# A change to a kernel

A Trainium2 kernel in raw Bass. Each change is traced through the code before it is run; then its result is given, and at the end why.

## The inputs

From the reference program:

~~~python
D_MODEL = 1024
BATCH = 1
SEQ = 512
DEPTH = 2
N_MIXERS = 2
N_HGRN_LAYERS = (DEPTH + 1) // 2
N_ATTN_LAYERS = DEPTH // 2
HGRN_EXPAND = 128
HGRN_HEADS = D_MODEL // HGRN_EXPAND
HGRN_KEY_DIM = HGRN_EXPAND
HGRN_VAL_DIM = D_MODEL // HGRN_HEADS
HGRN_QK_WIDTH = HGRN_HEADS * HGRN_KEY_DIM
HGRN_V_WIDTH = HGRN_HEADS * HGRN_VAL_DIM
HGRN_IN_WIDTH = 2 * HGRN_QK_WIDTH + 2 * HGRN_V_WIDTH
HGRN_CHUNK = 64
ATTN_HEAD_DIM = 128
DILATED_GROUPS = ((128, 1), (512, 4), (2048, 16))
HEADS_PER_GROUP = 4
N_GROUPS = len(DILATED_GROUPS)
ATTN_HEADS = HEADS_PER_GROUP * N_GROUPS
ATTN_WIDTH = ATTN_HEADS * ATTN_HEAD_DIM
ROPE_THETA = 10000.0
D_FF = ((8 * D_MODEL // 3 + 255) // 256) * 256
NORM_EPS = 1e-6
DEPTH_2 = 1
D_RNN = D_MODEL
RG_HEADS = 4
RG_BLOCK = D_RNN // RG_HEADS
RG_C = 8.0
CONV4_WIDTH = 4
D_CONV = D_MODEL
CONV3_WIDTH = 3
D_FF_2 = ((8 * D_MODEL + 3 * 256 - 1) // (3 * 256)) * 256
PLE_DIM = 256
EPS = 1e-6
W_IN = sum(IN_SPLITS)
_drawn_inputs = setup_inputs
def setup_inputs(seed=0):
    out = dict(first_inputs(seed))
    for name, value in second_inputs(seed + 1).items():
        if name != "x":
            out[name + "_2"] = value
    return out
def setup_inputs(seed=0):
    import zlib
    import numpy as np
    out = dict(_drawn_inputs(seed))
    spreads = {}
    factors = {'hgrn_out_norm': 3.08,
     'b_rg_r_2': 61.482,
     'b_rg_i_2': 32.893,
     'g_ple_2': 7.301,
     'norm_ffn': 3.586,
     'attn_w_qkv': 3.229,
     'attn_w_out': 3.226}
    for name, (base, spread) in spreads.items():
        noise = np.random.default_rng([zlib.crc32(name.encode()), seed]).standard_normal(out[name].shape)
        drawn = base * np.exp(spread * noise) if base else spread * noise
        out[name] = __import__('jax').numpy.asarray(drawn.astype(out[name].dtype))
    for name, factor in factors.items():
        out[name] = (out[name] * factor).astype(out[name].dtype)
    return out
~~~

## The kernel

This version passes the check below. Parts that the changes do not touch are left out, as marked.

~~~python
from contextlib import ExitStack
import itertools
import numpy as np
import concourse.bass as bass
from concourse import mybir
F32 = mybir.dt.float32
F32R = mybir.dt.float32r
U8 = mybir.dt.uint8
ALU = mybir.AluOpType
ACT = mybir.ActivationFunctionType
AX_X = mybir.AxisListType.X
P = 128
S = 512
# ... lines 14 to 17 left out
TT = S // P
HG = 8
AH = 12
GH = 4
# ... lines 22 to 25 left out
CUT = 32
# ... lines 27 to 71 left out
PAN = panel_plan()
# ... lines 73 to 91 left out
class Chain:
    def __init__(self, eng, sem):
        self.eng, self.sem, self.base, self.k, self.i, self.per = eng, sem, 0, 0, None, 0
    def now(self):
        return self.base + self.k if self.i is None else self.per * self.i + (self.base + self.k)
    def step(self, ins):
        ins.then_inc(self.sem, 1)
        self.k += 1
    def settle(self):
        self.eng.wait_ge(self.sem, self.now())
    def link(self, ins):
        self.step(ins)
        self.settle()
# ... lines 105 to 114 left out
def build(nc, wall, x_t, p_t, vecs_d, ident_d, cs_d, lmask_d, amask_d, sel_d, out_t):
    with ExitStack() as ctx:
        UNIT = 4 * S
        def sb(name, shape, dt=F32):
            return ctx.enter_context(nc.sbuf_tensor(name, shape, dt))
        def sem(name):
            return ctx.enter_context(nc.semaphore(name))
# ... lines 122 to 132 left out
        rstd = sb("rstd", [P, S])
        rcol = sb("rcol", [P, 2 * TT])
        ones_r = sb("ones_r", [P, P], F32R)
        ones = ones_r[:].bitcast(F32)
        ident = sb("ident", [P, P])
# ... lines 138 to 142 left out
        amask = sb("amask", [P, 4, P])
        region["sel"] = (nc.sbuf_base + 31) // 32 * 32
        sel = sb("sel", [P, GH, P])
        mst = sb("mst", [P, AH, TT])
# ... lines 147 to 154 left out
        def place(name, where, unit, shape, dt=F32):
            return nc.alloc_sbuf_tensor_at(name, shape, dt, offset=region[where] + int(unit * UNIT))
# ... lines 157 to 176 left out
        aqk = place("aqk", "a", 0, [P, 2 * AH, S])
        av = place("av", "a", 24, [P, 3, TT, S])
        o_raw = place("o_raw", "a", 0, [P, AH, S])
        ao_hi = place("ao_hi", "a", 12, [P, AH, S], F32R)
        ao_lo = place("ao_lo", "a", 24, [P, AH, S], F32R)
# ... lines 182 to 187 stand in the diff
        erow = place("erow", "a", 12, [GH, 3, S])
        fac = place("fac", "a", 36, [P, 3, S], F32R)
        trow = place("trow", "a", 39, [GH, S])
        x4 = place("x4", "a", 0, [P, KC, S])
        x4_hi = place("x4_hi", "a", 8, [P, KC, S], F32R)
# ... lines 193 to 203 left out
        sum_hi = [place(f"sum_hi{a}", where, 0, [P, S], F32R) for a, where in enumerate(("sq", "un"))]
        sum_lo = [place(f"sum_lo{a}", where, 1, [P, S], F32R) for a, where in enumerate(("sq", "un"))]
        p_hi = place("p_hi", "ssq2", 0, [P, 2, S], F32R)
        p_lo = place("p_lo", "un", 0, [P, 2, S], F32R)
        PB = [ctx.enter_context(nc.psum_tensor(f"bank{i}", [P, S], F32)) for i in range(8)]
        MS = PB[4]
# ... lines 210 to 223 left out
        group_free = sem("group_free")
# ... lines 225 to 227 left out
        dve_chain = sem("dve_chain")
# ... lines 229 to 236 left out
        columns_scaled = sem("columns_scaled")
# ... lines 238 to 281 left out
        rot_ready = sem("rot_ready")
        v_ready = sem("v_ready")
        qk_ready = sem("qk_ready")
        s_done = sem("s_done")
        max_ready = sem("max_ready")
# ... lines 287 to 292 stand in the diff
        sums_ready = sem("sums_ready")
        lrows_done = sem("lrows_done")
        lrow_ready = sem("lrow_ready")
        row_diff = sem("row_diff")
        row_exp = sem("row_exp")
        fac_made = sem("fac_made")
# ... lines 299 to 333 left out
        def wait_apart(eng, s, value):
            eng.wait_ge(s, value)
            eng.sem_inc(waits_apart, 1)
# ... lines 337 to 379 left out
        def score_bank(hd):
            return PB[5] if hd < GH else PB[5 + hd % 2]
        def turn_bank(hd):
            return PB[7] if hd < GH or hd % 2 == 0 else MS
        def weigh_bank(hd):
            return PB[7] if hd < GH else PB[(4, 5, 6, 7, 2, 3, 2, 3)[hd - GH]]
        def factor_bank(hd):
            return PB[(5, 6, 7, 4)[hd % 4]]
        def scores_of(hd):
            return s_ab[0 if hd < GH else hd % 2]
        def turned_scores(hd):
# ... lines 391 to 405 stand in the diff
            return (PB[6], PB[7]) if (g, t) == (0, 2) else (PB[0], PB[1]) if (g, t) == (0, 3) else pair(GRP[f"a{g}"] + t)
        def rg_banks(q):
            return [PB[n] for n in ((4, 5), (6, 7), (0, 1), (2, 3))[q]]
        def tokens(t):
            return slice(t * S // 2, (t + 1) * S // 2)
        def part_bank(t, c):
            return PB[5 + c] if t else pair(GRP["gate"] + 3)[c]
        def sum_bank(t):
            return PB[7] if t else MS
        def ple_banks(q):
            return (PB[5], PB[6]) if q == 2 else pair(GRP["ple"] + q)
        def rx_banks(t):
            return [PB[n] for n in ((0, 1), (2, 3), (6, 7), (4, 5))[t]]
        block = ctx.enter_context(nc.Block())
        @block.sync
        def _(sp):
            def load_panels(a, b):
                n = (b - a) // 2
                with sp.Fori(0, n) as i:
                    for s in range(2):
                        sp.wait_ge(lo_ready, i * 2 + (a + s - 1))
                        sp.dma_start(raw[:, (a + s) % 2, :], wall[i * 2 + (a + s)]).then_inc(raw_loaded[(a + s) % 2], 16)
                if (b - a) % 2:
                    sp.wait_ge(lo_ready, b - 2)
                    sp.dma_start(raw[:, (b - 1) % 2, :], wall[b - 1]).then_inc(raw_loaded[(b - 1) % 2], 16)
# ... lines 431 to 436 left out
            sp.dma_start(h[:, 0, :], x_v[:, 0, :]).then_inc(x0_loaded, 16)
            first_weights(0)
            sp.dma_start(h[:, 1, :], x_v[:, 1, :]).then_inc(x_loaded[0], 16)
            first_weights(1)
            for j in range(1, KC // 2):
                sp.dma_start(h[:, 2 * j:2 * j + 2, :], x_v[:, 2 * j:2 * j + 2, :]).then_inc(x_loaded[j], 16)
                first_weights(j + 1)
            for n in range(2, 4):
                sp.dma_start(raw[:, n % 2, :], wall[MIX[n]]).then_inc(raw_loaded[n % 2], 16)
            sp.dma_start(ident[:], ident_d).then_inc(const_loaded, 16)
            sp.dma_start(amask[:], amask_d).then_inc(const_loaded, 16)
            sp.dma_start(lmask_f[:], lmask_d).then_inc(const_loaded, 16)
            sp.wait_ge(consts_ready, 2)
            for a in (0, FAC_LO):
                sp.dma_start(sel[a:a + GH, :, :], sel_d).then_inc(const_loaded, 16)
            for n in range(4, HOUT):
                sp.wait_ge(lo_ready, n - 1)
                sp.dma_start(raw[:, n % 2, :], wall[MIX[n]]).then_inc(raw_loaded[n % 2], 16)
# ... lines 455 to 461 stand in the diff
            for p in range(PAN["ple"], PAN["end"]):
                at = PAN["end"] - 1 if p == PAN["ple"] else p - 1
                sp.wait_ge(lo_ready, p - 1)
                sp.dma_start(raw[:, p % 2, :], wall[at]).then_inc(raw_loaded[p % 2], 16)
            out_v = out_t.rearrange("(k p) s -> p k s", p=P)
            stores = ((0, 0, 2), (0, 2, 4), (0, 6, 8), (0, 4, 6), (1, 0, 2), (1, 2, 4), (1, 6, 8), (1, 4, 6))
            for t, a, b in stores:
                if a < OUT_SPLIT:
                    sp.wait_ge(out_ready, OUT_SPLIT * t + b)
                else:
                    sp.wait_ge(out_ready_pool, (KC - OUT_SPLIT) * (t + 1))
                sp.dma_start(out_v[:, a:b, tokens(t)], h[:, a:b, tokens(t)]).then_inc(out_stored, 16)
            sp.wait_ge(out_stored, 16 * len(stores))
        @block.gpsimd
        def _(pool):
# ... lines 477 to 500 left out
            def out_pieces(p, a, b):
# ... lines 502 to 508 left out
                if b == 4:
                    pool.wait_ge(out_lo, 4 * (p - HOUT) + 4)
                    pool.sem_inc(lo_ready, 1)
# ... lines 512 to 528 left out
            for n, (a, b) in enumerate(FIRST_PIECES):
                for p in range(2):
                    pool.wait_ge(first_hi, 2 * n + p + 1)
                    c = slice(a * HALF, b * HALF)
                    nc.gpsimd.tensor_tensor(first_wlo[p][:, c], first_raw[p][:, c], first_whi[p][:, c].bitcast(F32),
                                            ALU.subtract).then_inc(first_lo, 1)
            pool.wait_ge(first_lo, 2 * len(FIRST_PIECES))
            pool.sem_inc(lo_ready, 2)
# ... lines 537 to 566 left out
            for t in range(2):
# ... lines 568 to 570 left out
                for j in range(OUT_SPLIT, KC):
                    x = h[:, j, tokens(t)]
                    nc.gpsimd.tensor_tensor(x, x, rstd[:, tokens(t)], ALU.mult).then_inc(out_ready_pool, 1)
        @block.scalar
        def _(act):
            ch = Chain(act, act_chain)
            def af(out, in_, func, **k):
                return nc.scalar.activation(out, in_, func, **k)
            def conv(p, i=None, step=2):
# ... lines 580 to 584 left out
                else:
                    act.wait_ge(raw_loaded[s], i * (8 * step) + 16 * (p // 2))
                    act.wait_ge(panel_done, i * step + (p - 1))
                af(w_hi[:, s, :], raw[:, s, :], ACT.Copy).then_inc(hi_ready, 1)
# ... lines 589 to 600 left out
            def upper(m, j):
# ... lines 602 to 608 left out
                af(u_hi[:, j, :], h[:, j, :], ACT.Copy, scale=gain_of(m, j)).then_inc(uhi_ready, 1)
            def upper_sums(m):
                for a in range(2 if m == TWIN else 1):
                    act.wait_ge(sum_added, SQ0[m] + (2 * KC - 1 + a if m == TWIN else KC))
                    af(sum_hi[a][:], (ssq2 if a else ssq)[:], ACT.Copy).then_inc(sum_upper, 1)
            def norm_scale(m):
                act.wait_ge(ms_ready, m + 1)
                if m == TWIN:
                    ch.link(af(rstd2[:], MS[:], ACT.Ln, bias=eps[:, 0:1], scale=1.0 / DM))
                    af(rstd2[:], rstd2[:], ACT.Exp, scale=-0.5).then_inc(r4_ready, 1)
                    act.wait_ge(t5_ready, 1)
                    ch.link(af(rstd[:], sq[:, 0, :], ACT.Ln, bias=eps[:, 0:1], scale=1.0 / DM))
                    af(rstd[:], rstd[:], ACT.Exp, scale=-0.5).then_inc(r5_ready, 1)
                    return
                ch.step(af(rstd[:], MS[:], ACT.Ln, bias=eps[:, 0:1], scale=1.0 / DM))
                if m == 0:
                    ch.step(af(rcol[:, 0:TT], PB[5][:, 0:TT], ACT.Ln, bias=eps[:, 0:1], scale=1.0 / DM))
                ch.settle()
                af(rstd[:], rstd[:], ACT.Exp, scale=-0.5).then_inc(rstd_ready, 1)
                if m == 0:
# ... lines 629 to 638 stand in the diff
                        conv(p0 + per * q + t + 2)
                    if ahead and q < 2:
                        conv(p0 + per * (q + 1) + 1)
                    for j in (2 * q, 2 * q + 1):
                        upper(m, j)
# ... lines 644 to 680 left out
            act.sem_inc(hi_ready, 2)
# ... lines 682 to 701 left out
            def by_tokens(p0, g, n_th, col, tile):
                conv(p0 + 2)
                for t in range(TT):
# ... lines 705 to 709 left out
                    if t % 2:
                        ins.then_inc(group_free, 1)
# ... lines 712 to 742 left out
            def head_upper(hd):
                act.wait_ge(o_made, hd - (HG - 2) + 1)
                af(o_hi[:, hd, :], root_bank(hd)[:], ACT.Copy).then_inc(ohi_made, 1)
# ... lines 746 to 772 left out
            head_upper(HG - 2)
            head_upper(HG - 1)
            residual(PAN["hgrn_out"], 1, 1, ahead=True)
            ffn(0, 1)
            def exps(hd):
# ... lines 778 to 784 stand in the diff
                        ins = af(s_ab[1][:, n, :], s_ab[1][:, n, :], ACT.Exp, bias=cols[:, r + 1, n:n + 1],
                                 scale=ATT_SCALE, accum_out=cols[:, r + 3, n:n + 1])
                ins.then_inc(p_ready, 1)
            def turned(hd):
                act.wait_ge(pt_done, hd + 1)
                if hd < GH:
                    af(pt_b[:, 1:TT, :], MS[:, P:S].rearrange("p (n c) -> p n c", c=P), ACT.Copy)
                af(turned_scores(hd), turn_bank(hd)[:].rearrange("p (n c) -> p n c", c=P), ACT.Copy)\
                    .then_inc(pt_ready, 1)
            def halves(g, t):
                for c in range(2):
                    bank = qk_banks(g, t)[c]
                    act.wait_ge(qk_ready, 4 * g + t)
                    af(rot[0:64, c, :], bank[64:128, :], ACT.Copy)
                    af(rot[64:128, c, :], bank[0:64, :], ACT.Copy).then_inc(rot_ready, 1)
            def values(g, c):
                if c < TT - 1:
                    act.wait_ge(tok_done, (TT - 1) * (2 + g) + c + 1)
                else:
                    act.wait_ge(panel_done, (PAN["a0"] + 4, PAN["v1"], PAN["v2"])[g] + 2)
                k = (TT if g else 0) + c
# ... lines 806 to 819 stand in the diff
                af(ao_hi[:, hd, :], factor_bank(hd)[:], ACT.Copy).then_inc(aohi_ready, 1)
            for t in range(4):
                act.wait_ge(panel_done, PAN["a0"] + t + 1)
                if t == 0:
                    conv(PAN["a0"] + t + 2)
                    norm_scale(2)
                halves(0, t)
                if t:
                    conv(PAN["a0"] + t + 2)
                if t == 3:
                    column_scale()
            conv(PAN["a0"] + 6)
            for c in range(TT):
                values(0, c)
            conv(PAN["a0"] + 7)
            for g in (1, 2):
                for t in range(4):
                    p, hd = PAN[f"a{g}"] + t, 4 * (g - 1) + t
                    act.wait_ge(panel_done, p + 1)
                    if hd:
                        turned(hd - 1)
                    halves(g, t)
                    conv(p + 2)
                    exps(hd)
            conv(PAN["v1"] + 2)
            turned(7)
# ... lines 846 to 854 stand in the diff
            exps(10)
# ... lines 856 to 863 stand in the diff
            act.wait_ge(fac_zeroed, 1)
            for g in range(3):
                act.wait_ge(fac_made, g + 1)
                af(fac[0:GH, g, :], erow[:, g, :], ACT.Copy).then_inc(fac_upper, 1)
            values(2, 0)
# ... lines 869 to 888 left out
            for t in range(4):
# ... lines 890 to 896 left out
                for j in (2 * t, 2 * t + 1):
                    act.wait_ge(x4_made, j + 1)
                    af(x4_hi[:, j, :], x4[:, j, :], ACT.Copy).then_inc(x4_upper, 1)
# ... lines 900 to 902 left out
            act.wait_ge(group_free, GRP["rg"] + 2)
            for s in range(2):
                for q in range(4):
# ... lines 906 to 917 left out
                    if s == 0:
                        ins.then_inc(group_free, 1)
                    else:
                        act.wait_ge(ig_ready, 2 * q + 2)
                        act.sem_inc(group_free, 1)
# ... lines 923 to 944 left out
            for j in range(KC):
# ... lines 946 to 954 left out
                af(m_hi[:, j, :], un[:, s, :], ACT.Copy, scale=0.5).then_inc(mhi_ready, 1)
            residual(PAN["rg_out"], 1, 5)
            ffn(2, 5)
            for q in range(4):
# ... lines 959 to 962 left out
                for c in range(2):
                    ins = af(side[:, 2 * q + c, :], ple_banks(q)[c][:], ACT.Copy)
                    if q == 0 and c == 0:
                        act.wait_ge(group_free, GRP["ple"] + 2)
                ins.then_inc(group_free, 1)
# ... lines 968 to 990 left out
            def last_factor(t):
                af(sum_bank(t)[:, tokens(t)], rstd[:, tokens(t)], ACT.Exp, scale=-0.5).then_inc(rstd_ready, 1)
            def last_factor_out(t):
                act.wait_ge(rstd_ready, 8 + t)
                af(rstd[:, tokens(t)], rstd[:, tokens(t)], ACT.Exp, scale=-0.5).then_inc(rstd_out, 1)
# ... lines 996 to 1014 left out
        def _(dve):
            ch = Chain(dve, dve_chain)
            tt, ts, stt = nc.vector.tensor_tensor, nc.vector.tensor_scalar, nc.vector.scalar_tensor_tensor
            cp = nc.vector.tensor_copy
            def lower(m, j):
                dve.wait_ge(uhi_ready, KC * m + j + 1)
                stt(u_lo[:, j, :], h[:, j, :], vec(GAIN[m] + (KC if m == TWIN else 0), j), u_hi[:, j, :].bitcast(F32),
                    ALU.mult, ALU.subtract).then_inc(u_ready, 1)
# ... lines 1023 to 1033 left out
            def residual(p0, g0, per, r, m):
                for q in range(4):
                    dve.wait_ge(panel_done, p0 + per * (q + 1))
                    for c in range(2):
                        j = 2 * q + c
                        tt(h[:, j, :], h[:, j, :], pair(g0 + q)[c][:], ALU.add).then_inc(h_ready, 1)
                    dve.wait_ge(h_ready, KC * r + 2 * q + 2)
                    dve.sem_inc(group_free, 1)
# ... lines 1042 to 1051 left out
            def scaled_pair(g, tiles, ready, before):
                for c in range(2):
                    tt(tiles[c], pair(g)[c][:], rstd[:], ALU.mult).then_inc(ready, 1)
                dve.wait_ge(ready, before + 2)
                dve.sem_inc(group_free, 1)
            def ffn(f, r, m):
                dve.wait_ge(rstd_ready, m + 1)
                with dve.Fori(0, FT // 2) as i:
                    ch.enter(i, 4)
                    for s in range(2):
                        g = GRP[f"up{f}"] + s
                        dve.wait_ge(panel_done, i * 2 + (PAN[f"up{f}"] + s + 1))
                        tt(sq[:, s, :], pair(g)[0][:], rstd[:], ALU.mult).then_inc(sgin_ready, 1)
                        tt(un[:, s, :], pair(g)[1][:], rstd[:], ALU.mult).then_inc(group_free, 1)
                        dve.wait_ge(group_free, i * 2 + (g + 3))
# ... lines 1067 to 1069 left out
                        tt(act_lo[:, i * 2 + s, :], un[:, s, :], act_hi[:, i * 2 + s, :].bitcast(F32),
                           ALU.subtract).then_inc(act_ready, 1)
                ch.leave(FT // 2)
                if f == 2:
                    dve.wait_ge(p_loaded, 16)
                    ch.link(cp(p_hi[:], un[:]))
                    tt(p_lo[:], un[:], p_hi[:].bitcast(F32), ALU.subtract).then_inc(pf_ready, 1)
                residual(PAN[f"down{f}"], GRP[f"down{f}"], 3, r, m + 1)
            dve.wait_ge(vecs_loaded, 16)
            def first_sums(j):
                total = PB[6][:]
                dve.wait_ge(sq_ready, j + 1)
                if j == 1:
                    tt(total, first_sq[:, 0, :], first_sq[:, 1, :], ALU.add).then_inc(sum_added, 2)
                elif j:
                    dve.wait_ge(sum_added, j)
                    tt(total if j < KC - 1 else ssq[:], total, first_sq[:, j, :], ALU.add).then_inc(sum_added, 1)
# ... lines 1087 to 1111 left out
            def both_scaled(n, t, ready, before):
# ... lines 1113 to 1116 left out
                dve.sem_inc(group_free, 1)
# ... lines 1118 to 1129 left out
            def keys(p):
# ... lines 1131 to 1133 left out
                ts(key[p % 2][:], forget[:], -1.0, 1.0, ALU.mult, ALU.add).then_inc(key_ready, 1)
# ... lines 1135 to 1155 left out
            def take_products(p, a):
                n = 2 * STEPS * p + a
                dve.wait_ge(lev_done, n + 1)
                bank = PB[5 + a][:].rearrange("p (n c) -> p n c", c=P)
                s3 = scores[(2 * p + a) % 4][:].rearrange("p (n c) -> p n c", c=P)
                own = lmask[:, len(LEVELS):len(LEVELS) + 1, :].to_broadcast([P, TT, P])
                nc.vector.copy_predicated(s3, own, bank).then_inc(lev_free, 1)
            def take_level(p, l):
# ... lines 1164 to 1166 left out
                bank = level_bank(l)[:].rearrange("p (a n c) -> p a n c", a=2 * TT, c=span_of(l))
                nc.vector.copy_predicated(later_half(scores_of_pair[p % 2][:], l), level_mask(l), bank)\
                    .then_inc(lev_free, 2)
            def chunk_states(hd):
                bank, to = tail_bank(hd), states_of(hd)
# ... lines 1172 to 1188 left out
            def head_normed(hd):
# ... lines 1190 to 1194 left out
                tt(o_lo[:, hd, :], out, o_hi[:, hd, :].bitcast(F32), ALU.subtract).then_inc(oh_ready, 1)
# ... lines 1196 to 1200 left out
            def last_lower(hd):
                dve.wait_ge(ohi_made, hd - (HG - 2) + 1)
                tt(o_lo[:, hd, :], root_bank(hd)[:], o_hi[:, hd, :].bitcast(F32), ALU.subtract).then_inc(oh_ready, 1)
# ... lines 1204 to 1228 left out
            cp(lmask[:], lmask_f[:]).then_inc(masks_ready, 1)
# ... lines 1230 to 1233 left out
            cp(sel_r[:], sel[:]).then_inc(sel_ready, 1)
# ... lines 1235 to 1274 left out
            def rotate(g, t):
                for c in range(2):
                    j = (t // 2) * AH + GH * g + 2 * (t % 2) + c
                    dve.wait_ge(rot_ready, 2 * (4 * g + t) + c + 1)
                    bank = qk_banks(g, t)[c][:]
                    ch.step(tt(bank, bank, cs[:, 0, :], ALU.mult))
                    ch.link(tt(rot[:, c, :], rot[:, c, :], cs[:, 1, :], ALU.mult))
                    if g:
                        ins = tt(by_tile(aqk[:, j, :]), by_four(bank), by_four(rot[:, c, :]), ALU.add)
                    else:
                        ins = tt(aqk[:, j, :], bank, rot[:, c, :], ALU.add)
                ins.then_inc(qk_ready, 1)
                dve.wait_ge(qk_ready, 4 * g + t + 1)
                dve.sem_inc(group_free, 1)
            def spread(k, n=TT):
# ... lines 1290 to 1304 stand in the diff
                ch.settle()
                ts(cols[:, r + 1, :], mst[:, hd, :], -ATT_SCALE, None, ALU.mult).then_inc(max_ready, 1)
            def head_sums(hd):
                r = 4 * (hd % 2)
                dve.wait_ge(p_ready, hd + 1)
                if hd < GH:
# ... lines 1311 to 1320 stand in the diff
                ins = tt(cs[:, a, :], cs[:, a, :], rstd[:], ALU.mult)
            ch.link(ins)
            for t in range(4):
                rotate(0, t)
            for g in (1, 2):
                for t in range(4):
# ... lines 1327 to 1329 left out
                        head_sums(hd - 1)
                    maxima(hd)
                    if 0 < hd <= GH:
                        attended(hd - 1)
            nc.vector.memset(fac[:].bitcast(F32), 0.0).then_inc(fac_zeroed, 1)
# ... lines 1335 to 1350 stand in the diff
            ch.settle()
            dve.sem_inc(sums_ready, 1)
# ... lines 1353 to 1359 stand in the diff
            ch.link(nc.vector.reciprocal(trow[:], trow[:]))
            for g in range(3):
# ... lines 1362 to 1367 stand in the diff
                    .then_inc(fac_ready, 1)
            def weighted(hd):
                dve.wait_ge(fac_done, hd + 1)
                dve.wait_ge(oraw_ready, hd + 1)
                bank = factor_bank(hd)[:]
                tt(bank, o_raw[:, hd, :], bank, ALU.mult).then_inc(prod_ready, 1)
            for first in (0, 6):
                weighted(first)
                for hd in range(first, first + 6):
# ... lines 1377 to 1379 left out
                    tt(ao_lo[:, hd, :], factor_bank(hd)[:], ao_hi[:, hd, :].bitcast(F32), ALU.subtract)\
                        .then_inc(ao_ready, 1)
            residual(PAN["attn_out"], GRP["attn_out"], 2, 2, 3)
# ... lines 1383 to 1385 left out
            tt(sq[:, 0, :], sq[:, 0, :], PB[5][:], ALU.mult).then_inc(t5_ready, 1)
            dve.wait_ge(r5_ready, 1)
            ch.link(tt(rstd[:], rstd[:], rstd2[:], ALU.mult))
            dve.sem_inc(rstd_ready, 1)
            def rx_scale(t):
                dve.wait_ge(panel_done, PAN["rx"] + t + 1)
                for c in range(2):
                    b = rx_banks(t)[c][:]
                    tt(b, b, rstd[:], ALU.mult).then_inc(rx_scaled, 1)
            def rx_taps(t):
# ... lines 1396 to 1410 left out
                if t < 2:
                    dve.sem_inc(group_free, 1 if t else 3)
            def x4_lower(t):
                for j in (2 * t, 2 * t + 1):
                    dve.wait_ge(x4_upper, j + 1)
                    tt(x4_lo[:, j, :], x4[:, j, :], x4_hi[:, j, :].bitcast(F32), ALU.subtract).then_inc(x4_ready, 1)
# ... lines 1417 to 1423 left out
            for j in range(KC):
# ... lines 1425 to 1433 left out
                stt(cc[:, j, 1:S], b[:, 0:S - 1], vec(w + KC, 0), cc[:, j, 1:S], ALU.mult, ALU.add)\
                    .then_inc(group_free, 1)
# ... lines 1436 to 1445 left out
            for j in range(KC):
                s, g = j % 2, GRP["bg"] + j
                dve.wait_ge(decay_ready, 3 * j + 3)
                stt(m2[:, j, :], asq[:, s, :], 1.0, sq[:, s, :], ALU.add, ALU.mult).then_inc(m2_ready, 1)
                dve.wait_ge(panel_done, PAN["bg"] + j + 1)
                tt(un[:, s, :], pair(g)[1][:], rstd[:], ALU.mult).then_inc(bin_ready, 1)
                tt(gel[:, s, :], pair(g)[0][:], rstd[:], ALU.mult).then_inc(group_free, 1)
                if j >= 4:
                    scan(j - 4)
                dve.wait_ge(group_free, g + 3)
# ... lines 1456 to 1458 left out
            for j in range(KC):
                s, g = j % 2, GRP["yg"] + j
                dve.wait_ge(panel_done, PAN["yg"] + j + 1)
                tt(sq[:, s, :], pair(g)[0][:], rstd[:], ALU.mult).then_inc(yin_ready, 1)
                tt(un[:, s, :], pair(g)[1][:], rstd[:], ALU.mult).then_inc(yin_ready, 1)
                dve.wait_ge(yin_ready, 2 * j + 2)
                dve.sem_inc(group_free, 1)
# ... lines 1466 to 1470 left out
                tt(un[:, s, :], un[:, s, :], cc[:, j, :], ALU.add).then_inc(merged_ready, 1)
# ... lines 1472 to 1477 left out
            def gated(j, n, cut):
# ... lines 1479 to 1481 left out
                stt(h[:, j, cut], x, 0.5, h[:, j, cut], ALU.mult, ALU.add).then_inc(h_ready, 1)
# ... lines 1483 to 1486 left out
            for q in range(3):
                g = GRP["gate"] + q
                dve.wait_ge(panel_done, PAN["gate"] + q + 1)
                for c in range(2):
                    tt(sgate[:, 2 * q + c, :], pair(g)[c][:], rstd[:], ALU.mult).then_inc(pin_ready, 1)
                dve.wait_ge(pin_ready, 2 * q + 2)
                if q == 0:
                    dve.wait_ge(group_free, GRP["gate"] + 2)
                dve.sem_inc(group_free, 1)
# ... lines 1496 to 1535 left out
        def _(pe):
            def mm(out, lhsT, rhs, start=True, stop=True):
                return nc.tensor.matmul(out, lhsT, rhs, start=start, stop=stop, skip_group_check=True)
            def at(c, i, step):
                return c if i is None else i * step + c
            def panel(p, g, x_hi, x_lo, i=None, pstep=2, gstep=2, ks=tuple(range(KC)), first=True, last=True,
# ... lines 1542 to 1548 left out
                elif first:
                    pe.wait_ge(group_free, at(g + 1, i, gstep))
# ... lines 1551 to 1577 left out
            def first_panels():
# ... lines 1579 to 1588 left out
                pe.wait_ge(group_free, 2)
# ... lines 1590 to 1618 left out
            def by_tokens(p0, g, n_th, tile_of, beside=None):
                for s in range(2):
# ... lines 1621 to 1624 left out
                    for t in range(TT):
                        if s == 0 and t % 2 == 0 and n_th == 2:
                            pe.wait_ge(qk_ready, 2 + t // 2)
                        elif s == 0 and t % 2 == 0 and (n_th or t):
                            pe.wait_ge(group_free, g + t // 2 + 1)
# ... lines 1630 to 1636 left out
                        elif s:
# ... lines 1638 to 1640 left out
            def norm(m):
                if 0 < m < 6:
                    for a, bank in enumerate((MS, PB[5]) if m == TWIN else (MS,)):
                        pe.wait_ge(sum_split, splits_before(m) + a + 1)
                        mm(bank[:], ones_r[:], sum_hi[a][:], True, False)
                        ins = mm(bank[:], ones_r[:], sum_lo[a][:], False, True)
                else:
                    pe.wait_ge(sum_added, SQ0[m] + KC)
                    ins = mm(MS[:], ones[:], ssq[:])
                if m == 0:
                    for t in range(TT):
                        ins = mm(PB[5][:, t:t + 1], near(ssq, t), ones[:, 0:1])
                ins.then_inc(ms_ready, 1)
# ... lines 1654 to 1661 stand in the diff
                mm(sum_bank(t)[:, tokens(t)], ones[:], ssq[:, tokens(t)], True, False)
                for c in range(2):
                    pe.wait_ge(sq_ready, SQ0[7] + 6 + 2 * t + c + 1)
                    ins = mm(sum_bank(t)[:, tokens(t)], ones[:], sq8[:, 6 + c, tokens(t)], False, c == 1)
                ins.then_inc(ms_ready, 1)
            def last_gates(p, g):
                w = [t[:, p % 2, :].rearrange("p (k c) -> p k c", c=HALF) for t in (w_hi, w_lo)]
                def part(t, c, k, v, x, first, last):
                    return mm(part_bank(t, c)[:, tokens(t)], v[:, k, c * P:(c + 1) * P], x[:, k, tokens(t)], first, last)
                pe.wait_ge(hi_ready, p + 1)
                pe.wait_ge(group_free, g + 1)
# ... lines 1673 to 1689 left out
            def near(t, n):
                return t[:, n * P:(n + 1) * P]
            def far(t, n):
# ... lines 1693 to 1696 left out
            pe.sem_inc(group_free, 2)
# ... lines 1698 to 1703 left out
            def k_step(n, k, x_hi, x_lo):
                w = [t[:, n % 2, :].rearrange("p (k c) -> p k c", c=HALF) for t in (w_hi, w_lo)]
                if k == 0:
                    if n < HOUT:
                        pe.wait_ge(lo_ready, n + 1)
                    pe.wait_ge(group_free, n + 1)
# ... lines 1710 to 1768 left out
            def outputs(hd):
# ... lines 1770 to 1772 left out
                bank = tail_bank(hd)
# ... lines 1774 to 1779 left out
            def mean_squares(hd):
# ... lines 1781 to 1783 left out
                mm(root_bank(hd)[:], ones[:], sq[:, hd % 2, :]).then_inc(oms_done, 1)
# ... lines 1785 to 1827 left out
            def score(hd):
                pe.wait_ge(qk_ready, 4 * (hd // GH + 1))
                if hd == 0:
                    pe.wait_ge(v_ready, 1)
                if hd:
# ... lines 1833 to 1838 stand in the diff
                ins.then_inc(s_done, 1)
            def turn(hd):
                pe.wait_ge(p_ready, hd + 1)
                if 0 < hd <= GH:
                    pe.wait_ge(oraw_ready, hd)
                elif hd:
                    pe.wait_ge(pt_ready, hd - 1)
                for n in range(TT):
                    ins = nc.tensor.transpose(near(turn_bank(hd), n), scores_of(hd)[:, n, :], ident[:])
                    if hd < GH and n:
                        ins = nc.tensor.transpose(near(MS, n), s_ab[1][:, n, :], ident[:])
                ins.then_inc(pt_done, 1)
            def weigh(hd):
# ... lines 1852 to 1860 stand in the diff
            def rows(src, done):
                for g in range(3):
                    for n in range(TT):
                        ins = nc.tensor.transpose(PB[5 + g][0:GH, n * P:(n + 1) * P],
                                                  src[:, GH * g:GH * (g + 1), n], ident[:])
                ins.then_inc(done, 1)
            def factor(hd):
                pe.wait_ge(fac_ready, hd // GH + 1)
                if hd < 4:
                    pe.wait_ge(oraw_ready, 2 * GH)
                else:
                    pe.wait_ge(ao_ready, hd - 3)
                mm(factor_bank(hd)[:], sel_r[:, hd % GH, :], fac[:, hd // GH, :]).then_inc(fac_done, 1)
            panel(PAN["a0"], GRP["a0"], u_hi, u_lo, inputs=(u_ready, KC * 2))
            panel(PAN["a0"] + 1, GRP["a0"] + 1, u_hi, u_lo, m=2)
            panel(PAN["a0"] + 2, GRP["a0"] + 2, u_hi, u_lo, banks=qk_banks(0, 2), free=(group_free, GRP["a0"] + 2))
            token_columns()
            panel(PAN["a0"] + 3, GRP["a0"] + 3, u_hi, u_lo, banks=qk_banks(0, 3), free=(qk_ready, 1))
            by_tokens(PAN["a0"] + 4, GRP["a0"] + 4, 2, near)
            for t in range(4):
                panel(PAN["a1"] + t, GRP["a1"] + t, u_hi, u_lo)
                if t:
                    turn(t - 1)
# ... lines 1884 to 1889 left out
            for t in range(4):
                panel(PAN["a2"] + t, GRP["a2"] + t, u_hi, u_lo, beside=beside_a2 if t == 1 else None)
                turn(t + 3)
                score(t + 4)
            def beside_v1(s, t):
                if (s, t) == (0, 3):
# ... lines 1896 to 1910 stand in the diff
                    pe.wait_ge(row_diff, 1)
                    pe.wait_ge(sums_ready, 1)
# ... lines 1913 to 1922 stand in the diff
                    pe.wait_ge(sel_ready, 1)
                    factor(0)
                    factor(1)
                elif (s, t) == (1, 2):
                    factor(2)
                    factor(3)
                elif (s, t) == (1, 3):
                    factor(4)
                    factor(5)
            by_tokens(PAN["v1"], GRP["v1"], 3, far, beside_v1)
# ... lines 1933 to 1945 stand in the diff
            def beside_second(n):
                if n in (1, 2):
                    factor(n + 9)
            panel(p, g, ao_hi, ao_lo, ks=cuts[0], last=False, inputs=(ao_ready, 0), beside=beside_first)
            factor(8)
            factor(9)
# ... lines 1952 to 1962 left out
            for s in range(2):
# ... lines 1964 to 1966 left out
                for q in range(4):
                    g = GRP["rg"] + 4 * s + q
                    pe.wait_ge(group_free, g - 1)
# ... lines 1970 to 1985 left out
            for q in range(4):
                if q != 2:
                    pe.wait_ge(group_free, GRP["ple"] + q + 1)
# ... lines 1989 to 2010 left out
def _panels(i):
# ... lines 2012 to 2031 left out
    up2, down2 = ffn(i["w_gate_up_2"][0], i["w_down_2"][0])
# ... lines 2033 to 2039 left out
    out += whole(i["w_out_2"][0], 0, 4) + up2 + down2
# ... lines 2041 to 2049 left out
def _constants():
    inv = 1.0 / (np.float32(10000.0) ** (np.arange(0, P, 2, dtype=np.float32) / np.float32(P)))
    ang = inv.astype(np.float32)[:, None] * np.arange(S, dtype=np.float32)[None, :]
    cos, sin = np.cos(ang), np.sin(ang)
    cs = np.stack([np.concatenate([cos, cos]), np.concatenate([-sin, sin])], axis=1)
# ... lines 2055 to 2061 stand in the diff
        sel[k, k] = 1.0
    return np.eye(P, dtype=np.float32), cs.astype(np.float32), lmask, amask.astype(np.float32), sel
def kernel(**inputs):
    import concourse.bacc as _bacc
    from concourse.bass_utils import run_bass_kernel_spmd as _run
    i = {k: np.asarray(v) for k, v in inputs.items()}
    ident, cs, lmask, amask, sel = _constants()
    arrays = {
        "wall": _panels(i), "x_t": np.ascontiguousarray(i["x"][0].T), "p_t": np.ascontiguousarray(i["p_2"][0, 0].T),
        "vecs_in": np.ascontiguousarray(_vecs(i)), "ident_in": ident, "cs_in": cs, "lmask_in": lmask,
        "amask_in": amask, "sel_in": sel,
# ... lines 2073 to 2080 left out
~~~

## The check

Each version is built for the chip and then run in the instruction-level simulator with its race detector on. The run must end, and the outputs must be finite and agree with the reference within bounds. A version can fail by a data race, a semaphore race, a deadlock, NaN or inf, wrong values, a read of memory that it has not written, or a refusal by the build. The simulator fills memory that was never written with NaN and refuses most reads of bytes that still belong to an earlier tile. The race detector takes semaphore waits and drains, with what follows from them, as order. Queue order serves between TensorE's matmuls and transposes, except in the row-tile case below; on another engine it does not order a compute instruction's write after an earlier compute instruction's read, whatever the distance. It also counts as data races, when nothing orders them, two engines on one PSUM bank and 32-partition quadrant, reads included; two matmuls from different row tiles of one tiling mode into one bank and quadrant; and two Pool instructions in which different Q7 cores both read or both write the same 16 partitions, the cores being counted from each operand's start partition. A wait on an engine's compute instruction covers its earlier compute instructions. Most reads of SBUF or PSUM bytes last written under another tensor's name are refused, padding included.

## Change 1, to the kernel above

~~~diff
--- before.py
+++ after.py
@@ -182,6 +182,7 @@
         cs = place("cs", "a", 36, [P, 2, S])
         rot = place("rot", "a", 38, [P, 2, S])
         s_ab = [place("s_a", "a", 40, [P, TT, P]), place("s_b", "a", 41, [P, TT, P])]
+        av_moved = [place(f"av_moved{n}", "u" if n // 2 else "a", (n % 2) if n // 2 else 42 + n, [P, S]) for n in range(TT)]
         pt_a = place("pt_a", "a", 42, [P, TT, P])
         pt_b = place("pt_b", "a", 43, [P, TT, P])
         sel_r = place("sel_r", "sel", 0, [P, GH, P], F32R)
@@ -287,6 +288,9 @@
         p_ready = sem("p_ready")
         pt_done = sem("pt_done")
         pt_ready = sem("pt_ready")
+        blocks_turned = sem("blocks_turned")
+        v2_taken = sem("v2_taken")
+        v_moved = sem("v_moved")
         pv_done = sem("pv_done")
         oraw_ready = sem("oraw_ready")
         mrows_done = sem("mrows_done")
@@ -391,15 +395,21 @@
             return pt_a[:] if hd < GH else aqk[:, AH + hd, :].rearrange("p (n c) -> p n c", c=P)
         def row_bank(g):
             t = PB[5 + g][0:GH, :]
-            return t.rearrange("p (r a) -> p a r", r=TT) if g else t.rearrange("p (a r) -> p a r", r=TT)
-        def in_order(t):
+            return by_residue(t, g) if g else in_order(t)
+        def in_order(t, g=1):
+            if g == 2:
+                return t.rearrange("p (a b r) -> p a b r", b=TT, r=TT)
             return t.rearrange("p (a r) -> p a r", r=TT)
         def lrow(g):
             return ssq[0:GH, :] if g == 2 else sq[0:GH, g, :]
         def by_four(t):
             return t.rearrange("p (a r) -> p r a", r=TT)
-        def by_residue(t):
+        def by_residue(t, g=1):
+            if g == 2:
+                return t.rearrange("p (r b a) -> p a b r", r=TT, b=TT)
             return t.rearrange("p (r a) -> p a r", r=TT)
+        def blocks_of(hd):
+            return s_ab[hd % 2][:].rearrange("p n c -> p (n c)")[:, 0:TT * CUT]
         def by_tile(t):
             return t.rearrange("p (r a) -> p r a", r=TT)
         def qk_banks(g, t):
@@ -455,7 +465,14 @@
             load_panels(HOUT, PAN["a0"] + 2)
             sp.wait_ge(panel_done, PAN["a0"])
             sp.dma_start(cs[:], cs_d).then_inc(cs_loaded, 16)
-            load_panels(PAN["a0"] + 2, PAN["down2"] + 4)
+            load_panels(PAN["a0"] + 2, PAN["attn_out"] + 2)
+            sp.wait_ge(pv_done, GH)
+            sp.wait_ge(qk_ready, 12)
+            for n in range(TT):
+                sp.wait_ge(v2_taken, n + 1 if n < 2 else TT)
+                for b in range(TT):
+                    sp.dma_start(av_moved[n][CUT * b:CUT * (b + 1), :], av[b::TT, 2, n, :]).then_inc(v_moved, 16)
+            load_panels(PAN["attn_out"] + 2, PAN["down2"] + 4)
             sp.wait_ge(act_ready, 3 * FT)
             sp.dma_start(un[:], p_t.rearrange("(k p) s -> p k s", p=P)).then_inc(p_loaded, 16)
             load_panels(PAN["down2"] + 4, PAN["ple"])
@@ -629,10 +646,9 @@
                     ch.link(af(rcol[:, 0:TT], rcol[:, 0:TT], ACT.Exp, scale=-0.5))
             def column_scale():
                 act.wait_ge(columns_done, 1)
-                for n, bank in enumerate((PB[5], MS)):
-                    af(rcol[:, n * TT:(n + 1) * TT], bank[:].rearrange("p (k c) -> p k c", c=P)[:, :, 0], ACT.Copy)\
-                        .then_inc(columns_scaled, 1)
-                act.wait_ge(columns_scaled, 2)
+                bank = PB[5][:, 0:2 * TT * CUT].rearrange("p (k c) -> p k c", c=CUT)
+                af(rcol[:], bank[:, :, 0], ACT.Copy).then_inc(columns_scaled, 1)
+                act.wait_ge(columns_scaled, 1)
             def residual(p0, per, m, ahead=False):
                 for q in range(4):
                     for t in range(per - 1):
@@ -778,7 +794,7 @@
                 act.wait_ge(max_ready, hd + 1)
                 r = 4 * (hd % 2)
                 for n in range(TT):
-                    s_n = scores_of(hd)[:, n, :]
+                    s_n = scores_of(hd)[:, n, :] if hd < 2 * GH else blocks_of(hd)[:, n * CUT:(n + 1) * CUT]
                     ins = af(s_n, s_n, ACT.Exp, bias=cols[:, r + 1, n:n + 1], scale=ATT_SCALE,
                              accum_out=lst[:, hd, n:n + 1])
                     if hd < GH and n:
@@ -806,14 +822,19 @@
                 if (g, c) == (0, TT - 1):
                     act.wait_ge(group_free, GRP["a1"] + 1)
                 ins = af(av[:, g, c, :], token_bank(2 + g, c)[:], ACT.Copy, scale=rcol[:, k:k + 1])
-                if c % 2:
+                if g == 2:
+                    ins.then_inc(v2_taken, 1)
+                    if c % 2:
+                        act.wait_ge(v2_taken, c + 1)
+                        act.sem_inc(group_free, 1)
+                elif c % 2:
                     ins.then_inc(group_free, 1)
                 if c == TT - 1:
                     act.wait_ge(group_free, GRP[f"v{g}" if g else "a1"] + (4 if g else 2))
                     act.sem_inc(v_ready, 1)
             def attended(hd):
                 act.wait_ge(pv_done, hd + 1)
-                af(in_order(o_raw[:, hd, :]), by_residue(weigh_bank(hd)[:]), ACT.Copy)\
+                af(in_order(o_raw[:, hd, :], hd // GH), by_residue(weigh_bank(hd)[:], hd // GH), ACT.Copy)\
                     .then_inc(oraw_ready, 1)
             def weighted_upper(hd):
                 act.wait_ge(prod_ready, hd + 1)
@@ -846,9 +867,7 @@
             exps(8)
             exps(9)
             values(1, 0)
-            turned(8)
             values(1, 1)
-            turned(9)
             values(1, 2)
             values(1, 3)
             conv(PAN["v1"] + 3)
@@ -856,8 +875,6 @@
             exps(11)
             act.wait_ge(row_diff, 1)
             af(erow[:], erow[:], ACT.Exp, scale=ATT_SCALE).then_inc(row_exp, 1)
-            turned(10)
-            turned(11)
             conv(PAN["v2"] + 2)
             for hd in range(4, 6):
                 attended(hd)
@@ -1290,15 +1307,23 @@
                 return amask[:, k:k + 1, :].to_broadcast([P, n, P])
             def maxima(hd):
                 r = 4 * (hd % 2)
-                s_h = scores_of(hd)
+                s_h = scores_of(hd)[:]
                 dve.wait_ge(s_done, hd + 1)
                 bank = score_bank(hd)[:].rearrange("p (n c) -> p n c", c=P)
-                ch.step(tt(s_h[:], bank, spread(0 if hd < 2 * GH else 2), ALU.add))
+                if hd >= 2 * GH + 2:
+                    dve.wait_ge(blocks_turned, hd - 2 * GH - 1)
+                if hd >= 2 * GH:
+                    s_h = blocks_of(hd).rearrange("p (n c) -> p n c", c=CUT)
+                    bank = score_bank(hd)[:, 0:TT * CUT].rearrange("p (n c) -> p n c", c=CUT)
+                    mask = amask[:, 2:3, 0:CUT].to_broadcast([P, TT, CUT])
+                else:
+                    mask = spread(0)
+                ch.step(tt(s_h, bank, mask, ALU.add))
                 if hd < GH:
                     prev = PB[6][:, P:S].rearrange("p (n c) -> p n c", c=P)
                     ch.step(tt(s_ab[1][:, 1:TT, :], prev, spread(1, TT - 1), ALU.add))
                 ch.settle()
-                ch.step(nc.vector.tensor_reduce(mst[:, hd, :], s_h[:], AX_X, ALU.max))
+                ch.step(nc.vector.tensor_reduce(mst[:, hd, :], s_h, AX_X, ALU.max))
                 if hd < GH:
                     ch.link(nc.vector.tensor_reduce(cols[:, r + 3, 1:TT], s_ab[1][:, 1:TT, :], AX_X, ALU.max))
                     ch.step(tt(mst[:, hd, 1:TT], mst[:, hd, 1:TT], cols[:, r + 3, 1:TT], ALU.max))
@@ -1311,10 +1336,20 @@
                     ch.step(tt(lst[:, hd, 1:TT], lst[:, hd, 1:TT], cols[:, r + 3, 1:TT], ALU.add))
             def attended(hd):
                 dve.wait_ge(pv_done, hd + 1)
-                if hd < GH:
+                g = hd // GH
+                if g == 0:
                     cp(o_raw[:, hd, :], weigh_bank(hd)[:]).then_inc(oraw_ready, 1)
                 else:
-                    cp(in_order(o_raw[:, hd, :]), by_residue(weigh_bank(hd)[:])).then_inc(oraw_ready, 1)
+                    cp(in_order(o_raw[:, hd, :], g), by_residue(weigh_bank(hd)[:], g)).then_inc(oraw_ready, 1)
+            def cleared(hd):
+                ch.step(nc.vector.memset(turned_scores(hd), 0.0))
+            def turned(hd):
+                dve.wait_ge(p_ready, hd + 1)
+                ch.settle()
+                for b in range(TT):
+                    rows = slice(CUT * b, CUT * (b + 1))
+                    ins = nc.vector.transpose(turned_scores(hd)[rows, :, rows], blocks_of(hd)[rows, :])
+                ins.then_inc(blocks_turned, 1)
             dve.wait_ge(cs_loaded, 16)
             dve.wait_ge(rstd_ready, 3)
             for a in range(2):
@@ -1335,16 +1370,22 @@
             head_sums(7)
             maxima(8)
             maxima(9)
+            cleared(8)
             head_sums(8)
+            turned(8)
             maxima(10)
+            cleared(9)
             head_sums(9)
+            turned(9)
             maxima(11)
+            cleared(10)
+            cleared(11)
             dve.wait_ge(mrows_done, 1)
             ch.link(cp(trow[:], PB[5][0:GH, :]))
             for g in (1, 2):
-                ch.link(tt(in_order(trow[:]), in_order(trow[:]), row_bank(g), ALU.max))
+                ch.link(tt(in_order(trow[:], g), in_order(trow[:], g), row_bank(g), ALU.max))
             for g in range(3):
-                ins = tt(in_order(erow[:, g, :]), row_bank(g), in_order(trow[:]), ALU.subtract)
+                ins = tt(in_order(erow[:, g, :], g), row_bank(g), in_order(trow[:], g), ALU.subtract)
             ins.then_inc(row_diff, 1)
             head_sums(10)
             head_sums(11)
@@ -1353,7 +1394,7 @@
             dve.wait_ge(row_exp, 1)
             dve.wait_ge(lrows_done, 1)
             for g in range(3):
-                tt(in_order(lrow(g)), row_bank(g), in_order(erow[:, g, :]), ALU.mult).then_inc(lrow_ready, 1)
+                tt(in_order(lrow(g), g), row_bank(g), in_order(erow[:, g, :], g), ALU.mult).then_inc(lrow_ready, 1)
             dve.wait_ge(lrow_ready, 3)
             ch.link(tt(trow[:], lrow(0), lrow(1), ALU.add))
             ch.link(tt(trow[:], trow[:], lrow(2), ALU.add))
@@ -1362,6 +1403,8 @@
                 tt(erow[:, g, :], erow[:, g, :], trow[:], ALU.mult).then_inc(fac_made, 1)
             for hd in (6, 7):
                 attended(hd)
+            turned(10)
+            turned(11)
             for g in range(3):
                 dve.wait_ge(fac_upper, g + 1)
                 tt(fac[FAC_LO:FAC_LO + GH, g, :], erow[:, g, :], fac[0:GH, g, :].bitcast(F32), ALU.subtract)\
@@ -1654,8 +1697,9 @@
             def token_columns():
                 pe.wait_ge(rstd_ready, 3)
                 for k in range(2 * TT):
-                    bank, tile_of = ((PB[5], near), (MS, far))[k // TT]
-                    ins = nc.tensor.transpose(near(bank, k % TT), tile_of(rstd, k % TT), ident[:])
+                    tile_of = (near, far)[k // TT]
+                    ins = nc.tensor.transpose(PB[5][:, k * CUT:(k + 1) * CUT], tile_of(rstd[0:CUT, :], k % TT),
+                                              ident[0:CUT, 0:CUT])
                 ins.then_inc(columns_done, 1)
             def last_sum(t):
                 pe.wait_ge(sum_added, SQ0[7] + 6)
@@ -1833,6 +1877,11 @@
                     pe.wait_ge(max_ready, hd if hd <= GH else hd - 1)
                 q, k = aqk[:, hd, :], aqk[:, AH + hd, :]
                 for n in range(TT):
+                    if hd >= 2 * GH:
+                        for b in range(TT):
+                            ins = mm(score_bank(hd)[CUT * b:CUT * (b + 1), CUT * n:CUT * (n + 1)], near(q, n)[:, b::TT],
+                                     near(k, n)[:, b::TT])
+                        continue
                     ins = mm(near(score_bank(hd), n), near(q, n), near(k, n))
                     if hd < GH and n:
                         ins = mm(near(PB[6], n), near(q, n), near(k, n - 1))
@@ -1852,9 +1901,13 @@
                 g, c = hd // GH, (hd % GH) * P
                 bank = weigh_bank(hd)
                 pe.wait_ge(v_ready, g + 1)
-                pe.wait_ge(pt_ready, hd + 1)
+                if g < 2:
+                    pe.wait_ge(pt_ready, hd + 1)
+                else:
+                    pe.wait_ge(blocks_turned, hd - 2 * GH + 1)
+                    pe.wait_ge(v_moved, 16 * TT * TT)
                 for n in range(TT):
-                    ins = mm(near(bank, n), av[:, g, n, c:c + P], turned_scores(hd)[:, n, :], True, g > 0 or n == 0)
+                    ins = mm(near(bank, n), (av_moved[n] if g == 2 else av[:, g, n, :])[:, c:c + P], turned_scores(hd)[:, n, :], True, g > 0 or n == 0)
                     if g == 0 and n:
                         ins = mm(near(bank, n), av[:, g, n - 1, c:c + P], pt_b[:, n, :], False, True)
                 ins.then_inc(pv_done, 1)
@@ -1896,15 +1949,12 @@
                     turn(7)
                     score(8)
                     score(9)
-                elif (s, t) == (1, 1):
-                    turn(8)
                 elif (s, t) == (1, 2):
-                    turn(9)
                     score(10)
                     score(11)
                 elif (s, t) == (1, 3):
                     pe.wait_ge(max_ready, AH)
-                    pe.wait_ge(pt_ready, 10)
+                    pe.wait_ge(pt_ready, 2 * GH)
                     rows(mst, mrows_done)
             def beside_v2(s, t):
                 if (s, t) == (0, 2):
@@ -1913,10 +1963,7 @@
                     rows(lst, lrows_done)
                 elif (s, t) == (0, 3):
                     pe.wait_ge(lrow_ready, 3)
-                    turn(10)
-                    turn(11)
                 elif (s, t) == (1, 0):
-                    pe.wait_ge(pt_ready, AH)
                     for hd in (4, 5, 6, 7):
                         weigh(hd)
                 elif (s, t) == (1, 1):
@@ -1933,13 +1980,12 @@
             by_tokens(PAN["v2"], GRP["v2"], 4, far, beside_v2)
             p, g, cuts = PAN["attn_out"], GRP["attn_out"], (range(0, 6), range(6, AH))
             def beside_first(n):
-                if n == 1:
+                if n == 3:
+                    factor(6)
+                    factor(7)
                     pe.wait_ge(group_free, GRP["attn_out"] + 2)
                     weigh(8)
                     weigh(9)
-                elif n == 3:
-                    factor(6)
-                    factor(7)
                 elif n in (4, 5):
                     pe.wait_ge(oraw_ready, n + 5)
                     weigh(n + 6)
@@ -2055,7 +2101,7 @@
     a, b = np.meshgrid(np.arange(P), np.arange(P), indexing="ij")
     lm = [(a // (2 * m) == b // (2 * m)) & (a % (2 * m) < m) & (b % (2 * m) >= m) for m in LEVELS]
     lmask = np.stack([*lm, a == b], axis=1).astype(np.float32)
-    am = [b <= a, b >= a, (b <= a) & (b % 4 == a % 4)]
+    am = [b <= a, b >= a, b <= a % CUT]
     amask = np.stack([np.where(m, 0.0, MASKED) for m in am] + [lm[0].astype(np.float64)], axis=1)
     sel = np.zeros((GH, GH, P), np.float32)
     for k in range(GH):
~~~

### Trace

1. Hunks in order.
 - Four `av_moved` tiles ("a" 42, 43; "u" 0, 1).
 - Semaphores `blocks_turned`, `v2_taken`, `v_moved`.
 - Four-dim views for g = 2, and `blocks_of`.
 - SP splits `load_panels` and issues 16 partition-gathering DMAs.
 - `column_scale` and `token_columns` shrink to PB[5] alone.
 - `exps` and `maxima` use 32-column blocks for heads 8–11.
 - `values` increments `v2_taken`.
 - `turned(8..11)` moves from ACT/PE to DVE transposes, with `cleared`.
 - Row views are passed g.
 - `score` makes 32×32 block products; `weigh` reads `av_moved`.
 - `turn(8..11)` goes; factors 6 and 7 now precede weigh 8 and 9; mask 2 becomes `b <= a % CUT`.

2. Does the block layout select the dilation-16 keys? For g = 2, `by_tile`/`by_four` put token 4a+n at tile n, place a. `near(q, n)[:, b::TT]` takes a = 4i+b, so the token is 16i+4b+n: one residue modulo 16 per (n, b), 32 tokens each. The score lands at partition 32b+i, column 32n+j. Mask 2 on partition 32b+i allows j <= i. That is causal order in the residue.

3. Are the score matmuls legal? K is 128, M = 32, N = 32, and the outputs start at partitions 0, 32, 64, 96, permitted column-tile starts. They share a bank across column tiles in different quadrants, which the Trainium skill's PSUM page allows; only different row tiles may not. In one quadrant, n = 0..3 write disjoint columns, each a single complete group, so clearing bits loses no sum.

4. Score-bank reuse: `score(10)` writes PB[5] after `max_ready >= 9`, which is `maxima(8)`. `score(11)` waits 10, `maxima(9)`, for PB[6]. `score(8)` waits 7, covering `maxima(6)`. All are readers of the same bank.

5. `s_ab` reuse. `maxima(8)` writes s_a after `s_done >= 9`; PE issued `turn(7)` and earlier turns before `score(8)`, and matmuls complete in order, so the transposes that read s_a have ended. `maxima(10)` waits `blocks_turned >= 1`, `maxima(11)` waits 2, after the DVE transposes of 8 and 9. `cols` row reuse follows `head_sums(8)`, whose `p_ready >= 9` closes ACT's bias reads; 9 likewise.

6. `turned_scores(8)` is `aqk[:, 20]`, the key of head 8. Could `cleared(8)` destroy it before its score? It follows `maxima(9)`, which waited `s_done >= 10`, so `score(8)` has ended. `cleared(9)` follows `maxima(10)`; 10 and 11 follow `maxima(11)`. No key is lost.

7. The DVE transpose: `blocks_of(hd)[rows, :]` is [32, 128], four 32×32 blocks; the output is [32, 4, 32], key on partition 32b+j, column 32b+i of tile n. A VectorE transpose works within 32×32 blocks, so this fits. `ch.settle()` orders the memset before it; `p_ready >= hd + 1` orders ACT's exponentials. Off-diagonal blocks stay zero, so the K = 128 product is finite and exact. Input and output differ in rank, though both hold 128 elements per partition; the Trainium skill does not state a builder rule on that.

8. `av_moved[n][32b+i]` comes from `av[b::TT, 2, n, :]`, partition 4i+b, the token 16i+4b+n of step 2. The partition step sits in dim 0 of the DMA, the form the DMA page accepts as a partition address. Sixteen DMAs add 16 each: 256, and `weigh` waits `16 * TT * TT` = 256, the full total, so no partial count can release it.

9. Are those destinations free? "a" 42 and 43 hold `pt_a`, `pt_b`, used only for heads 0–3; SP waits `pv_done >= 4`. The "u" pieces go out at `v2_taken >= 4`; `values(2, 3)` first waits for `panel_done` of v2's second panel, so PE has finished the `u` operands. The source `av[2, 0]` needs count 1 and `av[2, 1]` needs 2, matching `n + 1`. Later `ao_lo[8..11]` overlays `av[2]` at units 32–35, but head 8's product needs `weigh(8)`, hence `v_moved`. The DMA reads are over.

10. SP order: panels through attn_out+1 are loaded before SP blocks on `v2_taken`. Load attn_out+1 waits `lo_ready >= attn_out`, the lower half of v2's last panel, which owes nothing to the moves. `weigh(8)` already needed `v_ready >= 3`, set by `values(2, 3)`, so ACT reached that copy before conversion of attn_out+2 could be required. No cycle appears there.

11. `v2_taken`: c = 1 waits 2 and c = 3 waits 4 before `group_free` rises, one rise each as before. `v_ready`'s wait on `group_free` keeps its count.

12. Removed waits: ACT's `pt_ready` now ends at 8. `turn(7)` waits 6, `rows` waits `2 * GH` = 8, `weigh(4..7)` wait 5–8; heads 8–11 use `blocks_turned`. `rows(mst)` writes PB[5..7]: `max_ready >= 12` frees 5 and 6, `pt_ready >= 8` frees PB[7] of `turned(6)`. Before `weigh(4..7)` on PB[4..7], `lrow_ready >= 3` frees 5–7, and MS was released by `turned(7)`.

13. Softmax rows: the transposed bank index is 128n+32b+i, `(r b a)`; the in-order index is `(a b r)`. Maxima, sums and ACT's `attended` copies of heads 8–11 pass g = 2. Permuted views have three free dims with steps 1, 32, 128.

14. `token_columns`: in [32, 128], identity [32, 32], out [128, 32] at columns 32k; eight fill 256 columns of PB[5]. `rstd` is equal across partitions, so column 0 of each piece is the wanted factor. `rcol` receives eight values in near, far order. One increment, wait 1. Any PE wait on `columns_scaled` would be in unprinted lines.

15. In `beside_first`, `factor(6)` waits `ao_ready >= 3`, `factor(7)` waits 4; then come `weigh(8)` and `weigh(9)`. Could ACT sit in `attended(8)` before `weighted_upper(3)`? The ACT lines that order these are left out. Weighted heads 0–5 need only factors 0–5 and `oraw_ready >= 8`, all from v2, so ACT order permitting they finish without PE. PB[2]/PB[3] keep the `group_free` guard, and `weigh(10)` still waits `oraw_ready >= 9`.

16. DVE `turned(10)` and `turned(11)` need only `p_ready` 11 and 12, already met in `head_sums`; they precede the `fac_upper` waits without a cycle.

17. Nothing printed fails. The riskiest access is the DMA into `u` and the old `pt` slots, closed by `sp.wait_ge(v2_taken, n + 1 if n < 2 else TT)` with `pv_done >= GH`. Remaining doubts are the unprinted ACT order around `attended(8)` (a hang) and the transpose's shapes (a refusal). The forecast is that it will pass.

Verdict before the run: it passes the check (chance of passing: 70 in 100).

### Result

The version passed the check.

## Why change 1 passed

A near version failed with a data race:

~~~text
RaceCondition: Single-core race (core 0)
WRITE(s_a_82) without proper synchronization with prior op READ(s_a_82) which is DVE instruction #504, but this WRITE is only synchronized with DVE instructions through #503.
Prior Instruction I-3033 : DVE StreamTranspose wait:S[dve_chain]>=192 out=[dt.float32@aqk_75_set+10240:[[12288, 32], [128, 4], [1, 32]]] in=[dt.float32@s_a_82_set:[[512, 32], [1, 128]]] 
Current Instruction I-3038 : DVE TensorTensor wait:S[s_done]>=11 out=[dt.float32@s_a_82_set:[[512, 128], [1, 128]]] in=[dt.float32@bank5_set:[[512, 128], [1, 128]], dt.float32@amask_set+256:[[512, 128], [0, 4], [1, 32]]] op=AluOpType.add  update:S[dve_chain]++1
~~~

From that version to this one:

~~~diff
--- before.py
+++ after.py
@@ -183,5 +183,5 @@
         rot = place("rot", "a", 38, [P, 2, S])
         s_ab = [place("s_a", "a", 40, [P, TT, P]), place("s_b", "a", 41, [P, TT, P])]
-        av_moved = [place(f"av_moved{n}", "a", unit, [P, S]) for n, unit in enumerate((42, 43, 38, 39))]
+        av_moved = [place(f"av_moved{n}", "u" if n // 2 else "a", (n % 2) if n // 2 else 42 + n, [P, S]) for n in range(TT)]
         pt_a = place("pt_a", "a", 42, [P, TT, P])
         pt_b = place("pt_b", "a", 43, [P, TT, P])
@@ -469,7 +469,6 @@
             sp.wait_ge(pv_done, GH)
             sp.wait_ge(qk_ready, 12)
-            sp.wait_ge(fac_made, 3)
             for n in range(TT):
-                sp.wait_ge(v2_taken, n + 1)
+                sp.wait_ge(v2_taken, n + 1 if n < 2 else TT)
                 for b in range(TT):
                     sp.dma_start(av_moved[n][CUT * b:CUT * (b + 1), :], av[b::TT, 2, n, :]).then_inc(v_moved, 16)
@@ -1312,4 +1311,6 @@
                 dve.wait_ge(s_done, hd + 1)
                 bank = score_bank(hd)[:].rearrange("p (n c) -> p n c", c=P)
+                if hd >= 2 * GH + 2:
+                    dve.wait_ge(blocks_turned, hd - 2 * GH - 1)
                 if hd >= 2 * GH:
                     s_h = blocks_of(hd).rearrange("p (n c) -> p n c", c=CUT)
~~~

The easiest place to break was the reuse of `s_a`. `turned(8)` reads `blocks_of(8)`, the first 128 columns of `s_ab[0]`, with four DVE transposes, and `maxima(10)` then writes the same columns from the same engine.

`dve.wait_ge(s_done, hd + 1)` gives 11 for head 10 and cannot order the pair. `score(10)` needs only `max_ready` 9, which `maxima(8)` supplies before the transposes.

The lines `if hd >= 2 * GH + 2:` and `dve.wait_ge(blocks_turned, hd - 2 * GH - 1)` keep it right. They wait for 1 at head 10 and 2 at head 11. `ins.then_inc(blocks_turned, 1)` sits on the last of the four transposes, and a wait on it covers the earlier ones.

The near version lacked those two lines. Its message names the pair: I-3033, a StreamTranspose reading `s_a_82`, and I-3038, the TensorTensor that waits only for `S[s_done]>=11` and is ordered through #503, while the read is #504. The same hazard on `s_b` at head 11 is likely; no run shows it.

The deciding rule comes from the check: queue order on an engine other than TensorE does not order a write after an earlier read, whatever the distance. Whether the chip would corrupt data is not run; the Trainium skill calls the VectorE queue strict FIFO but gives no rule for this write after a read.

The trace in hindsight. The forecast was right. Step 5 decided it: "`maxima(10)` waits `blocks_turned >= 1`, `maxima(11)` waits 2", the very wait whose absence made the near version race. 

Step 17 nevertheless ranked a different access, the DMA into `u` and the old `pt` slots, as the riskiest. The near version's message names the `s_a` reuse instead.

The pass settles two open doubts under the check: the rank difference of the transpose operands in step 7 was accepted by the build, and the order around `attended(8)` in step 15, which rested on left-out ACT lines, did not hang. Steps 14 and 15 also relied on unprinted lines.

To carry over. When a change adds an engine's own read of a buffer that the same engine later overwrites, as DVE does here with `s_ab`, look for a wait that covers that read (on its own increment or a later compute instruction's of that engine) or a drain before the overwrite; a wait on another engine's semaphore serves only if what that engine had waited for before its increment covers the read.
